# Token-major sums of squares for the input norm, and a staggered schedule for the small constants

A Trainium2 kernel in Tile, reviewed for correctness before it was run.

## The reference

~~~python
import jax, jax.numpy as jnp
from jax import lax
import numpy as np
D_MODEL = 2048
BATCH = 1
SEQ = 512
DEPTH = 1
HEAD_DIM = 64
A_Q_HEADS = 12
A_KV_HEADS = 4
A_GROUP = A_Q_HEADS // A_KV_HEADS
WINDOW = 128
BLOCK = 128
B_HEADS = 12
C_HEADS = 4
C_HEAD_DIM = 128
MEM_TOKENS = 256
N_BRANCHES = 3
A_WIDTH = A_Q_HEADS * HEAD_DIM
A_KV_WIDTH = A_KV_HEADS * HEAD_DIM
B_WIDTH = B_HEADS * HEAD_DIM
C_WIDTH = C_HEADS * C_HEAD_DIM
EPS = 1e-6
NEG = -1e30
IN_SIZES = (A_WIDTH, A_KV_WIDTH, A_KV_WIDTH, A_WIDTH,
            B_WIDTH, B_WIDTH, B_WIDTH, B_WIDTH, B_HEADS,
            C_WIDTH, C_WIDTH,
            N_BRANCHES * D_MODEL)
IN_WIDTH = sum(IN_SIZES)
IN_OFFSETS = tuple(int(o) for o in np.cumsum(IN_SIZES)[:-1])
kernel_name = "hybrid_swa_fox_memory_gated_block"
def rms_norm(x, gain):
    x32 = x.astype(jnp.float32)
    y = x32 * lax.rsqrt(jnp.mean(x32 * x32, axis=-1, keepdims=True) + EPS)
    return (y * gain.astype(jnp.float32)).astype(x.dtype)
def alibi_slopes(n_heads):
    h = jnp.arange(1, n_heads + 1, dtype=jnp.float32)
    return jnp.exp2(-8.0 * h / n_heads)
def sliding_window_attention(q, k, v, q_gain, k_gain, sinks):
    b, s, _, d = q.shape
    nb = s // BLOCK
    q = rms_norm(q, q_gain).astype(jnp.float32)
    k = rms_norm(k, k_gain).astype(jnp.float32)
    v = v.astype(jnp.float32)
    qb = q.reshape(b, nb, BLOCK, A_KV_HEADS, A_GROUP, d)
    pad = jnp.zeros((b, BLOCK, A_KV_HEADS, d), jnp.float32)
    kp = jnp.concatenate([pad, k], axis=1).reshape(b, nb + 1, BLOCK, A_KV_HEADS, d)
    vp = jnp.concatenate([pad, v], axis=1).reshape(b, nb + 1, BLOCK, A_KV_HEADS, d)
    kb = jnp.concatenate([kp[:, :-1], kp[:, 1:]], axis=2)
    vb = jnp.concatenate([vp[:, :-1], vp[:, 1:]], axis=2)
    scores = jnp.einsum('bnqkgd,bnskd->bnkgqs', qb, kb) * (d ** -0.5)
    qi = jnp.arange(BLOCK)[:, None]
    kj = jnp.arange(2 * BLOCK)[None, :]
    rel = qi + BLOCK - kj
    key_pos = jnp.arange(nb)[:, None, None] * BLOCK - BLOCK + kj[None]
    valid = (rel >= 0) & (rel < WINDOW) & (key_pos >= 0)
    slopes = alibi_slopes(A_Q_HEADS).reshape(A_KV_HEADS, A_GROUP)
    bias = -slopes[:, :, None, None] * rel.astype(jnp.float32)
    scores = jnp.where(valid[None, :, None, None], scores + bias[None, None], NEG)
    sink = sinks.astype(jnp.float32).reshape(A_KV_HEADS, A_GROUP)[None, None, :, :, None, None]
    m = jnp.maximum(jnp.max(scores, axis=-1, keepdims=True), sink)
    p = jnp.exp(scores - m)
    denom = jnp.sum(p, axis=-1, keepdims=True) + jnp.exp(sink - m)
    out = jnp.einsum('bnkgqs,bnskd->bnqkgd', p / denom, vb)
    return out.reshape(b, s, A_Q_HEADS * d)
def forgetting_attention(q, k, v, f_logit, q_gain, k_gain):
    b, s, h, d = q.shape
    nb = s // BLOCK
    q = rms_norm(q, q_gain).astype(jnp.float32)
    k = rms_norm(k, k_gain).astype(jnp.float32)
    v = v.astype(jnp.float32)
    log_f = jax.nn.log_sigmoid(f_logit.astype(jnp.float32))
    c = jnp.cumsum(log_f, axis=1).transpose(0, 2, 1)
    q_blocks = q.reshape(b, nb, BLOCK, h, d).transpose(1, 0, 2, 3, 4)
    cq_blocks = c.reshape(b, h, nb, BLOCK).transpose(2, 0, 1, 3)
    key_pos = jnp.arange(s)
    scale = d ** -0.5
    def block_fn(args):
        qb, cqb, n = args
        sc = jnp.einsum('bqhd,bshd->bhqs', qb, k) * scale + cqb[..., None] - c[:, :, None, :]
        qpos = n * BLOCK + jnp.arange(BLOCK)
        mask = key_pos[None, :] <= qpos[:, None]
        sc = jnp.where(mask[None, None], sc, NEG)
        p = jax.nn.softmax(sc, axis=-1)
        return jnp.einsum('bhqs,bshd->bqhd', p, v)
    out = lax.map(block_fn, (q_blocks, cq_blocks, jnp.arange(nb)))
    return out.transpose(1, 0, 2, 3, 4).reshape(b, s, h * d)
def memory_attention(q, mk, mv, q_gain, k_gain):
    b, s, h, d = q.shape
    q = rms_norm(q, q_gain).astype(jnp.float32)
    mk = rms_norm(mk, k_gain).astype(jnp.float32)
    sc = jnp.einsum('bthd,bmhd->bhtm', q, mk) * (d ** -0.5)
    p = jax.nn.softmax(sc, axis=-1)
    out = jnp.einsum('bhtm,bmhd->bthd', p, mv.astype(jnp.float32))
    return out.reshape(b, s, h * d)
def hybrid_layer(x, mem, norm_gain, mem_norm_gain, w_in, b_forget,
                 q_gain_a, k_gain_a, sinks_a, q_gain_b, k_gain_b, q_gain_c, k_gain_c,
                 w_mem_kv, w_branch_a, w_branch_b, w_branch_c, w_out):
    b, s, _ = x.shape
    hn = rms_norm(x, norm_gain)
    proj = hn @ w_in
    (qa, ka, va, za, qb, kb, vb, zb, fb, qc, zc, gate_logits) = jnp.split(proj, IN_OFFSETS, axis=-1)
    ya = sliding_window_attention(qa.reshape(b, s, A_Q_HEADS, HEAD_DIM),
                                  ka.reshape(b, s, A_KV_HEADS, HEAD_DIM),
                                  va.reshape(b, s, A_KV_HEADS, HEAD_DIM),
                                  q_gain_a, k_gain_a, sinks_a).astype(x.dtype)
    ua = (ya * jax.nn.silu(za)) @ w_branch_a
    yb = forgetting_attention(qb.reshape(b, s, B_HEADS, HEAD_DIM),
                              kb.reshape(b, s, B_HEADS, HEAD_DIM),
                              vb.reshape(b, s, B_HEADS, HEAD_DIM),
                              fb + b_forget, q_gain_b, k_gain_b).astype(x.dtype)
    ub = (yb * jax.nn.silu(zb)) @ w_branch_b
    mkv = rms_norm(mem, mem_norm_gain) @ w_mem_kv
    mk, mv = jnp.split(mkv, 2, axis=-1)
    mlen = mem.shape[1]
    yc = memory_attention(qc.reshape(b, s, C_HEADS, C_HEAD_DIM),
                          mk.reshape(b, mlen, C_HEADS, C_HEAD_DIM),
                          mv.reshape(b, mlen, C_HEADS, C_HEAD_DIM),
                          q_gain_c, k_gain_c).astype(x.dtype)
    uc = (yc * jax.nn.silu(zc)) @ w_branch_c
    g = jax.nn.sigmoid(gate_logits.reshape(b, s, N_BRANCHES, D_MODEL))
    y = g[:, :, 0] * ua + g[:, :, 1] * ub + g[:, :, 2] * uc
    return x + y @ w_out
def setup_inputs(seed: int = 0) -> dict:
    key = jax.random.key(seed)
    ks = jax.random.split(key, 20)
    f32 = jnp.float32
    nrm = lambda k, shape: jax.random.normal(k, shape, f32)
    return {
        "x": nrm(ks[0], (BATCH, SEQ, D_MODEL)),
        "mem": nrm(ks[1], (BATCH, MEM_TOKENS, D_MODEL)),
        "norm_gain": 1.0 + 0.02 * nrm(ks[2], (DEPTH, D_MODEL)),
        "mem_norm_gain": 1.0 + 0.02 * nrm(ks[3], (DEPTH, D_MODEL)),
        "w_in": nrm(ks[4], (DEPTH, D_MODEL, IN_WIDTH)) * D_MODEL ** -0.5,
        "b_forget": 3.0 + 0.5 * nrm(ks[5], (DEPTH, B_HEADS)),
        "q_gain_a": 1.0 + 0.02 * nrm(ks[6], (DEPTH, HEAD_DIM)),
        "k_gain_a": 1.0 + 0.02 * nrm(ks[7], (DEPTH, HEAD_DIM)),
        "sinks_a": 0.5 * nrm(ks[8], (DEPTH, A_Q_HEADS)),
        "q_gain_b": 1.0 + 0.02 * nrm(ks[9], (DEPTH, HEAD_DIM)),
        "k_gain_b": 1.0 + 0.02 * nrm(ks[10], (DEPTH, HEAD_DIM)),
        "q_gain_c": 1.0 + 0.02 * nrm(ks[11], (DEPTH, C_HEAD_DIM)),
        "k_gain_c": 1.0 + 0.02 * nrm(ks[12], (DEPTH, C_HEAD_DIM)),
        "w_mem_kv": nrm(ks[13], (DEPTH, D_MODEL, 2 * C_WIDTH)) * D_MODEL ** -0.5,
        "w_branch_a": nrm(ks[14], (DEPTH, A_WIDTH, D_MODEL)) * A_WIDTH ** -0.5,
        "w_branch_b": nrm(ks[15], (DEPTH, B_WIDTH, D_MODEL)) * B_WIDTH ** -0.5,
        "w_branch_c": nrm(ks[16], (DEPTH, C_WIDTH, D_MODEL)) * C_WIDTH ** -0.5,
        "w_out": nrm(ks[17], (DEPTH, D_MODEL, D_MODEL)) * D_MODEL ** -0.5,
    }
def reference(x, mem, norm_gain, mem_norm_gain, w_in, b_forget,
              q_gain_a, k_gain_a, sinks_a, q_gain_b, k_gain_b, q_gain_c, k_gain_c,
              w_mem_kv, w_branch_a, w_branch_b, w_branch_c, w_out):
    for layer in range(DEPTH):
        x = hybrid_layer(x, mem, norm_gain[layer], mem_norm_gain[layer], w_in[layer], b_forget[layer],
                         q_gain_a[layer], k_gain_a[layer], sinks_a[layer],
                         q_gain_b[layer], k_gain_b[layer], q_gain_c[layer], k_gain_c[layer],
                         w_mem_kv[layer], w_branch_a[layer], w_branch_b[layer], w_branch_c[layer],
                         w_out[layer])
    return x
_drawn_inputs = setup_inputs
def setup_inputs(seed=0):
    import zlib
    import numpy as np
    out = dict(_drawn_inputs(seed))
    spreads = {}
    factors = {'norm_gain': 8.0,
     'mem_norm_gain': 8.0,
     'b_forget': 2.972,
     'q_gain_a': 8.0,
     'k_gain_a': 8.0,
     'sinks_a': 200.0,
     'q_gain_b': 8.0,
     'k_gain_b': 8.0,
     'q_gain_c': 8.0,
     'k_gain_c': 8.0}
    for name, (base, spread) in spreads.items():
        noise = np.random.default_rng([zlib.crc32(name.encode()), seed]).standard_normal(out[name].shape)
        drawn = base * np.exp(spread * noise) if base else spread * noise
        out[name] = __import__('jax').numpy.asarray(drawn.astype(out[name].dtype))
    for name, factor in factors.items():
        out[name] = (out[name] * factor).astype(out[name].dtype)
    return out
~~~

## The kernel before

This version passed the check below.

Parts that the change does not touch are left out, as marked.

~~~python
import heapq
import itertools
from contextlib import ExitStack
import numpy as np
import concourse.bass as bass
import concourse.tile as tile
from concourse import mybir
from concourse._compat import with_exitstack
from concourse.masks import make_identity
F32 = mybir.dt.float32
F32R = mybir.dt.float32r
AF = mybir.ActivationFunctionType
ALU = mybir.AluOpType
AX = mybir.AxisListType
PSUM = bass.MemoryType.PSUM
P = 128
D = 2048
S = 512
M = 256
KT = D // P
NT = S // P
EPS = 1e-6
NEG = -1e30
QA, KA, VA, ZA = 0, 768, 1024, 1280
QB, KB, VB, ZB, FB = 2048, 2816, 3584, 4352, 5120
QC, ZC, GATE = 5132, 5644, 6156
UK = 2
BOFF = (0, 512, 1024, 896)
BASES_B = ((15, 24, 35.5, 46, 54, 70.5), (15, 24, 34.5, 47, 58, 71.5))
BASES_A = (12, 19, 23.5, 37.5, 43, 48.5, 52, 69.5, 73.5, 78.5, 83, 89)
BASES_C = (10, 18, 26, 34)
STEPS_B = (-11, -8, -4, -2, 0, 1, 1.5, 2.5, 3, 5, 12, 12.5, 14, 15.5)
STEPS_A = (-6, -5, 0, -1.5, 6.5, 8, 11)
STEPS_C = (-7, -5, 0.5, 1, 6.5, 8, 11)
@with_exitstack
def tile_hybrid_block(ctx, tc, xT, x, memT, mem, ng, mng, w_in, b_forget, gqa, gka, sinks, gqb, gkb, gqc, gkc,
                      w_mem, w_a, w_b, w_c, w_out, relm, out):
    nc = tc.nc
    ve, ac, po, pe, sy = nc.vector, nc.scalar, nc.gpsimd, nc.tensor, nc.sync
    cp = ctx.enter_context(tc.tile_pool(name="cp", bufs=1))
    yp = ctx.enter_context(tc.tile_pool(name="yp", bufs=1))
    wp = ctx.enter_context(tc.tile_pool(name="wp", bufs=2))
    psp = tc.tile_pool(name="ps", bufs=1, space=PSUM)
# ... lines 44 to 46 left out
    cp.tile([P, 96], F32, name="lead")
    ident = cp.tile([P, P], F32, name="ident")
    make_identity(nc, ident)
    ah = [cp.tile([P, UK, S], F32R, name=f"ah{i}", tag=f"ah{i}") for i in range(KT // UK)]
    al = [cp.tile([P, UK, S], F32R, name=f"al{i}", tag=f"al{i}") for i in range(KT // UK)]
    def place(n, name, dtype=F32):
        return yp.tile([P, 2, S], dtype, tag=f"ys{n}", name=name)
# ... lines 54 to 56 left out
            ys[br, i // 2] = place({"B": 0, "A": 3, "C": 6}[br] + i // 2, f"ys{br}{i // 2}")
        return ys[br, i // 2][:, i % 2, :]
    rstdb = cp.tile([P, S], F32, name="rstdb")
    relt = cp.tile([P, 256], F32, name="relt")
    ngt = cp.tile([P, KT], F32, name="ngt")
    mngt = cp.tile([P, KT], F32, name="mngt")
    ac.dma_start(out=ngt, in_=ng)
    gains = {}
    mhalf = cp.tile([P, 8], F32, name="mhalf")
    po.memset(mhalf, -0.5)
    ac.activation(relt[:, :8], mhalf, AF.Exp)
    def late_constants():
        sy.dma_start(out=mngt, in_=mng)
        sy.dma_start(out=bfor, in_=b_forget.partition_broadcast(P))
        sy.dma_start(out=nsink, in_=sinks.partition_broadcast(P))
        later(20, lambda: po.tensor_scalar(nsink, nsink, -1.0, None, op0=ALU.mult))
        sy.dma_start(out=relt, in_=relm)
        for name, g, d in (("qa", gqa, 64), ("ka", gka, 64), ("qb", gqb, 64), ("kb", gkb, 64), ("qc", gqc, 128), ("kc", gkc, 128)):
            t = cp.tile([P, 1], F32, name=f"g_{name}")
            for o in range(0, P, d):
                sy.dma_start(out=t[o:o + d, :], in_=g)
            if name[0] == "q":
                t2 = cp.tile([P, 1], F32, name=f"gs_{name}")
                later(20, lambda t=t, t2=t2, d=d: ve.tensor_scalar(t2, t, float(np.float32(d) ** np.float32(-0.5)), None,
                                                                   op0=ALU.mult))
                t = t2
            gains[name] = t
    nsink = cp.tile([P, 12], F32, name="nsink")
    bfor = cp.tile([P, 12], F32, name="bfor")
    rstds = cp.tile([P, 16], F32, name="rstds")
    rstd, rstd2, mrstd = rstds[:, 0:NT], rstds[:, NT:2 * NT], rstds[:, 2 * NT:2 * NT + 2]
    cq = cp.tile([P, NT, 12], F32, name="cq")
    cdram = nc.dram_tensor("c_rows", (12, S), F32, kind="Internal").ap()
    ysd = {n: nc.dram_tensor(f"ys_{n}", (k * P, S), F32, kind="Internal").ap() for n, k in (("A", 6), ("B", 6), ("C", 4))}
    gdr = [nc.dram_tensor(f"gates_{i}", (S, D), F32, kind="Internal").ap() for i in range(3)]
    yad = nc.dram_tensor("y_alpha", (D // 2, 1024), F32, kind="Internal").ap()
    cnt = [0]
    agenda, seq = [], itertools.count()
    clock = [0.0]
    def at_slot(t, f):
        heapq.heappush(agenda, (t, next(seq), f))
    def later(dt, f):
        at_slot(clock[0] + dt, f)
    def tick():
        clock[0] += 0.5
        while agenda and agenda[0][0] <= clock[0]:
            heapq.heappop(agenda)[2]()
        for c in list(chains):
# ... lines 105 to 114 left out
    class Chain:
        def __init__(self, base, steps):
            self.base = base
            self.steps = list(steps)
            chains.append(self)
        def advance(self):
            while self.steps and self.base + self.steps[0][0] <= clock[0]:
                o, takes, f = self.steps[0]
                if any(free[n] < takes.count(n) for n in takes):
                    self.base = clock[0] + 0.5 - o
                    return
                for n in takes:
                    free[n] -= 1
                self.steps.pop(0)
                f()
            if not self.steps:
                chains.remove(self)
                chain_end[0] = clock[0]
    def w_tile(which, dtype=F32R):
        return wp.tile([P, 2, 512], dtype, tag=f"w{which}", name=f"w{which}{cnt[0]}")
    def weights(r0, segs, rows):
# ... lines 136 to 138 left out
        for w, c0, cn in segs:
            if rows:
                src = w[r0:r0 + 2 * P, c0:c0 + cn].rearrange("(k p) n -> p k n", p=P)
            else:
                src = w[r0:r0 + P, c0:c0 + 2 * cn].rearrange("p (k n) -> p k n", n=cn)
            sy.dma_start(out=raw[:, :, n:n + cn], in_=src)
            n += cn
        return raw, n
# ... lines 147 to 160 left out
    def psum_pj(name):
        return ps.tile([P, 512], F32, tag="pj", bufs=4, name=name)
    class Stream:
# ... lines 164 to 173 left out
        def fetch(self, i):
            while self.fetched <= min(i, len(self.units) - 1):
                name, segs, kind, act, evac, pre, u, nu, banks = self.units[self.fetched]
                self.raw[self.fetched] = weights(u * P if kind == "mem" else u * UK * P, segs, kind != "mem")
                self.fetched += 1
        def load(self, i):
            while self.next_load <= min(i, len(self.units) - 1):
                j = self.next_load
                name, segs, kind, act, evac, pre, u, nu, banks = self.units[j]
                if pre is not None and kind != "mem":
                    pre(u)
                if j == 0:
                    self.loaded[j] = first_unit(segs)
                    self.fetched = 1
                else:
                    self.fetch(j)
                    self.loaded[j] = w_split(*self.raw.pop(j))
                    if kind == "mem":
                        pre(u)
                self.next_load += 1
        def run(self, i):
            self.load(i + 1)
            if i >= 8:
                self.fetch(i + 2)
# ... lines 198 to 200 left out
            last = u == nu - 1
            if kind == "mem":
                work = [(2 * c + t, c, 0, t) for c in range(2) for t in range(2)]
            elif last:
                work = [(b, k, k, b) for b in range(4) for k in range(UK)]
            else:
                work = [(b, k, k, b) for k in range(UK) for b in range(4)]
            todo = {}
            for b, w, k, t in work:
# ... lines 210 to 224 left out
            if i == 0:
                seqs = [[q[o] for q in seqs[4 * k:4 * k + 4]] for k in range(UK) for o in range(3)]
            done = 0
            for ops in seqs:
                for b, pb, a, m in ops:
                    todo[b] -= 1
                    pe.matmul(pb, a, m, start=b in fresh, stop=last and not todo[b])
                    fresh.discard(b)
                    done += 1
                    if last and not todo[b]:
                        evac(b, banks[b])
                    if done % 3 == 0:
                        tick()
    st = Stream()
    def act_x(u):
        return ah[u], al[u]
    tok = tc.tile_pool(name="tok", bufs=1)
    tokp = tok.__enter__()
    early = tc.tile_pool(name="early", bufs=1)
    earlyp = early.__enter__()
    acc = earlyp.tile([P, UK, S], F32, name="acc")
    def x_part(u, t, k):
        g = ngt[:, u * UK + k:u * UK + k + 1]
        ac.activation(ah[u][:, k, :], t[:, k, :], AF.Copy, scale=g)
        return lambda: ve.scalar_tensor_tensor(out=al[u][:, k, :], in0=t[:, k, :], scalar=g, in1=f32(ah[u][:, k, :]),
                                               op0=ALU.mult, op1=ALU.subtract)
    def first_unit(segs):
        (w, c0, n), = segs
        raw, h, l = w_tile("a", F32), w_tile("b"), w_tile("c")
        t = earlyp.tile([P, UK, S], F32, tag="xraw", bufs=3, name="xraw0")
        res = []
        for k in range(UK):
            sy.dma_start(out=t[:, k, :], in_=xT[k * P:(k + 1) * P, :])
            sy.dma_start(out=raw[:, k, :n], in_=w[k * P:(k + 1) * P, c0:c0 + n])
        for k in range(UK):
            hi, lo = h[:, k, :], l[:, k, :]
            low = x_part(0, t, k)
            ve.tensor_copy(hi[:, :n], raw[:, k, :n])
            ve.tensor_sub(lo[:, :n], raw[:, k, :n], f32(hi[:, :n]))
            low()
            res.append((hi, lo, n))
        later(1, lambda: ac.activation(acc, t, AF.Square))
        return res
    def load_x(u):
        if u == 0:
            return
        t = earlyp.tile([P, UK, S], F32, tag="xraw", bufs=3, name=f"xraw{u}")
        sy.dma_start(out=t, in_=xT[u * UK * P:(u + 1) * UK * P, :].rearrange("(k p) n -> p k n", p=P))
        for k in range(UK):
            x_part(u, t, k)()
        sq = earlyp.tile([P, UK, S], F32, tag="xsq", bufs=2, name=f"xsq{u}")
        def square():
            ac.activation(sq, t, AF.Square)
            po.tensor_tensor(acc, acc, sq, op=ALU.add)
        later(1.5, square)
    def x_norm():
        ones = earlyp.tile([P, 2], F32, name="ones")
        po.memset(ones, 1.0)
        b = sbank("x_ss")
        ve.tensor_tensor(acc[:, 0, :], acc[:, 0, :], acc[:, 1, :], op=ALU.add)
        for t in range(NT):
            pe.matmul(b[:, 2 * t:2 * t + 2], acc[:, 0, t * P:(t + 1) * P], ones, start=(t == 0), stop=(t == NT - 1))
        v = earlyp.tile([P, NT], F32, name="v_x")
        ve.tensor_scalar(v, b[:, :2 * NT].rearrange("p (t c) -> p t c", c=2)[:, :, 0], 1.0 / D, EPS, op0=ALU.mult, op1=ALU.add)
        power(rstd, v, NT)
        later(2, lambda: ve.scalar_tensor_tensor(out=rstd2, in0=rstd, scalar=1.0 / 64, in1=rstd, op0=ALU.mult, op1=ALU.mult))
    def x_rows():
        bb = earlyp.tile([P, NT, P], F32, name="rstd_cols")
        ve.tensor_copy(bb, rstd.unsqueeze(2).to_broadcast([P, NT, P]))
        rb = sbank("rstd_rows")
        for t in range(NT):
            pe.matmul(rb[:, t * P:(t + 1) * P], bb[:, t, :], ident, start=(t == 0), stop=(t == NT - 1))
        ve.tensor_copy(rstdb, rb)
    def power(out_ap, v, n):
        po.tensor_tensor(out_ap, v, mhalf[:, :n], op=ALU.pow)
    def mem_norm(t0):
        ss = earlyp.tile([P, 2, 2], F32, name="ss_m")
        def load(t, c):
            r = earlyp.tile([P, 1024], F32, tag="xtok", bufs=2, name=f"xt{t}{c}")
            sy.dma_start(out=r, in_=mem[t * P:(t + 1) * P, c * 1024:(c + 1) * 1024])
            later(10, lambda: ac.activation(r, r, AF.Square, accum_out=ss[:, t, c:c + 1]))
        def finish():
            v = earlyp.tile([P, 2], F32, name="v_m")
            ve.tensor_tensor(v, ss[:, :, 0], ss[:, :, 1], op=ALU.add)
            ve.tensor_scalar(v, v, 1.0 / D, EPS, op0=ALU.mult, op1=ALU.add)
            power(mrstd, v, 2)
        for k in range(4):
            at_slot(t0 + 6 * k, lambda k=k: load(k // 2, k % 2))
        at_slot(t0 + 32, finish)
    def qk_tile(name, tag, n, bufs):
        return tokp.tile([P, NT, n], F32, tag=tag, bufs=bufs, name=name)
    def normalise(t, nh, hd, name, wait, bare=None):
        n = nh * hd
        r = cp.tile([P, 3, 8], F32, tag="nr", bufs=4, name=f"nr_{name}")
        ss, v, rs = (r[:, i, :nh] for i in range(3))
        tv = t.rearrange("p (h d) -> p h d", d=hd)
        def square():
            j = tokp.tile([P, 512], F32, tag="sc", bufs=2, name=f"sq_{name}")
            ac.activation(j[:, :n], t, AF.Square)
            later(1, lambda: mean(j))
        def mean(j):
            ve.tensor_reduce(ss, j[:, :n].rearrange("p (h d) -> p h d", d=hd), axis=AX.X, op=ALU.add)
            ve.tensor_scalar(v, ss, 1.0 / hd if bare is None else rstd2[:, bare:bare + 1], EPS, op0=ALU.mult, op1=ALU.add)
            power(rs, v, nh)
        def scale():
            if bare is not None:
                ve.tensor_scalar(rs, rs, rstd[:, bare:bare + 1], None, op0=ALU.mult)
            ve.tensor_tensor(tv, tv, rs.unsqueeze(2).to_broadcast([P, nh, hd]), op=ALU.mult)
        later(wait, square)
        later(wait + 3, scale)
    toks = {}
    klt, kcnt = [], [0]
    def evac_qk(key, tag, n, hd, bufs, scale=rstd, nt=NT, after=None, wait=0.5):
        nh = n // hd
        state = {}
        def f(b, pb, c0=0):
            if after is not None:
                after(b, pb)
            if b == 0:
                state["t"] = tokp.tile([P, nt, n], F32, tag=tag, bufs=bufs, name=f"t_{key}")
            t = state["t"]
            if scale is None:
                ac.copy(t[:, b, :], pb[:, c0:c0 + n])
            else:
                ac.activation(t[:, b, :], pb[:, c0:c0 + n], AF.Copy, scale=scale[:, b:b + 1])
            normalise(t[:, b, :], nh, hd, f"{key}{b}", wait, b if scale is None else None)
            if b == nt - 1:
                toks[key] = t
        return f
    def evac_v(key, nh):
        state = {}
        def f(b, pb, c0=0):
            if b == 0:
                state["v"] = tokp.tile([P, NT, nh, P], F32R, tag="V", bufs=1, name=f"V_{key}")
            v = state["v"]
            n = nh * 64
            src = pb[:, c0:c0 + n].rearrange("p (h d) -> p h d", d=64)
            ac.activation(v[:, b, :, 0:64], src, AF.Copy, scale=rstd[:, b:b + 1])
            ve.scalar_tensor_tensor(out=v[:, b, :, 64:128], in0=src, scalar=rstd[:, b:b + 1],
                                    in1=f32(v[:, b, :, 0:64]), op0=ALU.mult, op1=ALU.subtract)
            if b == NT - 1:
                toks[key] = v
        return f
    fl = cp.tile([P, NT, 12], F32, name="fl")
    def evac_f(b, pb):
        ve.scalar_tensor_tensor(out=fl[:, b, :], in0=pb[:, 384:396], scalar=rstd[:, b:b + 1], in1=bfor,
                                op0=ALU.mult, op1=ALU.add)
        if b == NT - 1:
            later(5, forget)
    def forget():
        def T(n):
            return earlyp.tile([P, NT * 12], F32, name=f"f_{n}")
# ... lines 377 to 395 left out
    def forget_rows(lfv):
# ... lines 397 to 401 left out
        rows = earlyp.tile([12, S], F32, name="f_rows")
        ve.tensor_copy(rows, tp[:12, :])
        zero = earlyp.tile([12, S], F32, name="f_zero")
        po.memset(zero, 0.0)
        cr = earlyp.tile([12, S], F32, name="f_cum")
# ... lines 407 to 419 left out
    def tbank(name):
        return ps.tile([P, 512], F32, tag="T", bufs=2, name=name)
    def sbank(name):
        return ps.tile([P, 512], F32, tag="S", bufs=2, name=name)
    def avbank(name):
        return ps.tile([P, 512], F32, tag="T", bufs=2, name=name)
# ... lines 426 to 430 left out
    def q_stack(tb, half, g, name, n=S):
        q = at.p.tile([P, S], F32R, tag="Q", bufs=3, name=name)
# ... lines 433 to 437 left out
    def k_stack(tb, half, g, name):
        kh = at.p.tile([P, S], F32R, tag="KH", bufs=3, name=name)
# ... lines 440 to 446 left out
        return kh, kl
    def split(dst_hi, dst_lo, src):
        ac.copy(dst_hi, src)
        def low():
# ... lines 451 to 453 left out
    def pv_out(av, dst, half, name):
        def copy():
            tmp = tokp.tile([P, 512], F32, tag="sc", bufs=2, name=name)
# ... lines 457 to 469 left out
    def head_B(h, kv):
        s = {}
        def s1(i):
            q, kh, kl, v, hv, cb = kv()
            if i == 0:
                s["p"] = at.p.tile([P, 1280], F32, tag="P", bufs=2, name=f"pB{h}")
                s["den"] = cp.tile([P, 16], F32, tag="den", bufs=2, name=f"denB{h}")
# ... lines 477 to 489 left out
        def sb(i):
            n = (i + 1) * P
            bi = at.p.tile([P, S], F32, tag="bias", bufs=2, name=f"biB{h}_{i}")
# ... lines 493 to 496 left out
        def s2(g):
            p = s["p"]
            if g == 0:
                s["hi"] = at.p.tile([P, 1280], F32R, tag="PH", bufs=1, name=f"phB{h}")
                s["lo"] = at.p.tile([P, 1280], F32R, tag="PL", bufs=1, name=f"plB{h}")
# ... lines 502 to 529 left out
    def head_A(h, kv):
        s = {}
        def s1(pr):
            q, kh, kl, v, hv = kv()
            if pr == 0:
                bi = s["bi"] = at.p.tile([P, S], F32, tag="bias", bufs=2, name=f"biA{h}")
                po.tensor_scalar(bi[:, :256], relt, -float(slopes[h]), None, op0=ALU.mult)
                p = at.p.tile([P, 1280], F32, tag="P", bufs=2, name=f"pA{h}")
                s["den"] = cp.tile([P, 16], F32, tag="den", bufs=2, name=f"denA{h}")
# ... lines 539 to 553 left out
        def s2(g):
            pv = s["p"]
            if g == 0:
                s["hi"] = at.p.tile([P, 1280], F32R, tag="PH", bufs=1, name=f"phA{h}")
                s["lo"] = at.p.tile([P, 1280], F32R, tag="PL", bufs=1, name=f"plA{h}")
# ... lines 559 to 582 left out
    def head_C(h, kv):
        s = {}
        def s1(pr):
            qh, ql, kh, kl, vh, vl = kv()
            if pr == 0:
                p = at.p.tile([P, 1280], F32, tag="P", bufs=2, name=f"pC{h}")
                s["den"] = cp.tile([P, 16], F32, tag="den", bufs=2, name=f"denC{h}")
# ... lines 590 to 604 left out
        def s2(j):
            pv = s["p"]
            if j == 0:
                s["hi"] = at.p.tile([P, 1280], F32R, tag="PH", bufs=1, name=f"phC{h}")
                s["lo"] = at.p.tile([P, 1280], F32R, tag="PL", bufs=1, name=f"plC{h}")
# ... lines 610 to 635 left out
    def heads_B(part):
        cache = {}
        def prep(pr, which):
            if which == "q":
                cb = at.p.tile([P, 2, S], F32, tag="cb", bufs=2, name=f"cb{part}{pr}")
# ... lines 641 to 646 left out
            f, g = (q_stack, "qb") if which == "q" else (k_stack, "kb")
            cache[pr, which] = [f(tb, e, gains[g], f"{which}B{part}{pr}{e}") for e in range(2)]
            later(1, lambda: release("T"))
        def mk(hl):
            def kv():
                q, k = cache[hl // 2, "q"][hl % 2], cache[hl // 2, "k"][hl % 2]
                return q, k[0], k[1], toks[f"vB{part}"], hl, cache[hl // 2, "c"][:, hl % 2, :]
            pre = [(STEPS_B[0], ["T", "Q", "Q", "cb"], lambda: prep(hl // 2, "q")),
                   (STEPS_B[1], ["T", "KH", "KH", "KL", "KL"], lambda: prep(hl // 2, "k"))] if hl % 2 == 0 else []
            return pre + head_B(part * 6 + hl, kv)
        return [mk(hl) for hl in range(6)]
    def heads_A():
        qc_, kc_ = {}, {}
        def prep_q(h):
            part, pr = h // 6, (h % 6) // 2
            tq = heads_T(toks[f"qA{part}"], pr * P, NT, f"tqA{h}")
            qc_[h // 2] = [q_stack(tq, e, gains["qa"], f"qA{h}{e}") for e in range(2)]
            later(1, lambda: release("T"))
        def prep_k(g):
            tk = heads_T(toks["kA"], (g // 2) * P, NT, f"tkA{g}")
            kc_[g] = k_stack(tk, g % 2, gains["ka"], f"kA{g}")
            later(1, lambda: release("T"))
        def mk(h):
# ... lines 670 to 676 left out
    def heads_C():
        cache = {}
        def prep_q(h):
            tq = heads_T(toks[f"qC{h // 2}"], (h % 2) * P, NT, f"tqC{h}")
            qh = at.p.tile([P, S], F32R, tag="Q", bufs=3, name=f"qhC{h}")
            ql = at.p.tile([P, S], F32R, tag="Q", bufs=3, name=f"qlC{h}")
            ac.activation(qh, tq, AF.Copy, scale=gains["qc"])
            later(1, lambda: ve.scalar_tensor_tensor(out=ql, in0=tq, scalar=gains["qc"], in1=f32(qh),
                                                     op0=ALU.mult, op1=ALU.subtract))
            cache["q", h] = (qh, ql)
            later(1, lambda: release("T"))
        def prep_k(h):
            tk = heads_T(toks["mk"], h * P, 2, f"tkC{h}")
            kh = at.p.tile([P, S], F32R, tag="KH", bufs=3, name=f"khC{h}")
            kl = at.p.tile([P, S], F32R, tag="KH", bufs=3, name=f"klC{h}")
            ac.activation(kh[:, :M], tk[:, :M], AF.Copy, scale=gains["kc"])
            later(1, lambda: ve.scalar_tensor_tensor(out=kl[:, :M], in0=tk[:, :M], scalar=gains["kc"],
                                                     in1=f32(kh[:, :M]), op0=ALU.mult, op1=ALU.subtract))
            cache["k", h] = (kh[:, :M], kl[:, :M])
            later(1, lambda: release("T"))
        def mk(h):
            def kv():
                return cache["q", h] + cache["k", h] + toks["mv"]
            return [(STEPS_C[0], ["T", "Q", "Q"], lambda: prep_q(h)), (STEPS_C[1], ["T", "KH", "KH"], lambda: prep_k(h))] + head_C(h, kv)
        return [mk(h) for h in range(4)]
    def two(f, g, split_at):
        def e(b, pb):
            f(b, pb, 0)
            g(b, pb, split_at)
        return e
    def b_chunks(part):
        c = part * 384
        st.add(f"qB{part}", [(w_in, QB + c, 384)], "tok", act_x, KT,
               evac_qk(f"qB{part}", "tq", 384, 64, 2, **({} if part else {"scale": None, "wait": 12})),
               None if part else load_x)
        segs = [(w_in, KB + c, 384)] + ([] if part else [(w_in, FB, 12)])
        st.add(f"kB{part}", segs, "tok", act_x, KT, evac_qk(f"kB{part}", "tk", 384, 64, 1, after=None if part else evac_f))
        st.add(f"vB{part}", [(w_in, VB + c, 384)], "tok", act_x, KT, evac_v(f"vB{part}", 6))
    b_chunks(0)
    n_p1 = len(st.units)
    b_chunks(1)
    n_p2 = len(st.units)
    for part in range(2):
        st.add(f"qA{part}", [(w_in, QA + part * 384, 384)], "tok", act_x, KT, evac_qk(f"qA{part}", "tq", 384, 64, 2))
    st.add("kvA", [(w_in, KA, 512)], "tok", act_x, KT, two(evac_qk("kA", "tk", 256, 64, 1), evac_v("vA", 4), 256))
    n_p3 = len(st.units)
    mact = {}
# ... lines 724 to 728 left out
    def mem_acts(u):
        t = tokp.tile([P, 512], F32, tag="sc", bufs=2, name=f"mraw{u}")
        tv = t.rearrange("p (k n) -> p k n", k=UK)
        sy.dma_start(out=tv, in_=memT[u * UK * P:(u + 1) * UK * P, :].rearrange("(k p) n -> p k n", p=P))
        hl = place(6 + u % 2, f"mhl{u}", F32R)
        h, l = (hl[:, i, :].rearrange("p (k n) -> p k n", k=UK) for i in range(2))
        mact[u] = (h, l)
        def part(k):
            g = mngt[:, u * UK + k:u * UK + k + 1]
            ac.activation(h[:, k, :], tv[:, k, :], AF.Copy, scale=g)
            later(0.5, lambda: ve.scalar_tensor_tensor(out=l[:, k, :], in0=tv[:, k, :], scalar=g, in1=f32(h[:, k, :]),
                                                       op0=ALU.mult, op1=ALU.subtract))
        for k in range(UK):
            if u == 0:
                part(k)
            else:
                later(1 + 0.5 * k, lambda k=k: part(k))
    ev_mk = evac_qk("mk", "tkC", 512, 128, 1, scale=mrstd, nt=2, wait=3)
    mvs = {}
    def evac_m(b, pb):
# ... lines 749 to 752 left out
        if t == 0:
            mvs["v"] = tokp.tile([P, 2, 2, 512], F32R, tag="VC", bufs=1, name="V_C")
        v = mvs["v"]
        ac.activation(v[:, 0, t, :], pb, AF.Copy, scale=mrstd[:, t:t + 1])
        ve.scalar_tensor_tensor(out=v[:, 1, t, :], in0=pb, scalar=mrstd[:, t:t + 1], in1=f32(v[:, 0, t, :]),
                                op0=ALU.mult, op1=ALU.subtract)
        if t == 1:
            toks["mv"] = (v[:, 0], v[:, 1])
    ev_c = [evac_qk(f"qC{i}", "tq", 256, 128, 2) for i in range(2)]
    zorder = (("B", 0), ("B", 2), ("B", 4), ("A", 0), ("A", 2), ("A", 4), ("C", 0), ("C", 2))
    zcol = {"A": ZA, "B": ZB, "C": ZC}
    def evac_z(c):
        state, mul = {}, []
        def f(b, pb):
# ... lines 767 to 770 left out
            if e == 0:
                state[b] = (at.p.tile([P, 2, S], F32, tag="cb", bufs=2, name=f"z{br}{i}") if c < 2
# ... lines 773 to 799 left out
    NP = KT // 2
    ax, ay = {}, {}
    FIRST = (("P1", 0, 0), ("P5", 1, 1), ("P6", 2, 3), ("P4", 3, 2))
    SECOND = (("P2", 1, 0), ("P7", 0, 2), ("P3", 2, 1))
# ... lines 804 to 811 left out
    def blocks(xs):
        return xs.rearrange("p k (t n) -> p (k t) n", t=2)
    def parts(hi, lo, src, dt=0.5):
        ac.copy(hi, src)
        later(dt, lambda: ve.tensor_tensor(lo, src, f32(hi), op=ALU.subtract))
    def x_tiles(u, name):
        ax[u] = tuple(cp.tile([P, 4, 256], F32R, tag=f"a{p}{u}", name=f"x{p}{name}{u}") for p in "hl")
        return ax[u]
    def y_tiles(u, name):
        ay[u] = tuple(gp[0].tile([P, 3, 256], F32R, tag=f"b{p}{u}", name=f"y{p}{name}{u}") for p in "hl")
# ... lines 822 to 841 left out
    class Late:
# ... lines 843 to 845 left out
        def step(self, what, i):
            while self.done[what] <= min(i, len(self.units) - 1):
                getattr(self.units[self.done[what]], what)()
                self.done[what] += 1
        def run(self, lo, hi):
            for i in range(lo, hi):
                self.step("load", i + 3)
# ... lines 853 to 858 left out
    def raw_tile():
        wcnt[0] += 1
        return gp[0].tile([P, 4, 512], F32, tag="raw", bufs=3, name=f"rawl{wcnt[0]}")
    def halves():
        n = wcnt[0]
        return ((w_tile("a"), w_tile("c")), (w_tile("b"), gp[0].tile([P, 2, 512], F32R, tag="wd", bufs=2, name=f"wd{n}")))
# ... lines 865 to 869 left out
    class Product:
        def __init__(self, dram, c, u, second, tags, banks, done, pre=None):
            self.dram, self.c, self.u, self.second, self.tags = dram, c, u, second, tags
            self.banks, self.done, self.pre = banks, done, pre
        def load(self):
            w, c, k = self.dram, self.c, 2 * self.u * P
            if self.pre is not None:
# ... lines 877 to 907 left out
        def run(self):
# ... lines 909 to 911 left out
            for n, (m, xa, wa) in enumerate(SECOND if self.second else FIRST):
                hi, lo = self.w[wa]
                for t in range(2):
                    if u == 0:
                        self.banks[m, t] = gp[1].tile([P, 512], F32, tag=self.tags[n], name=f"{m}_{wcnt[0]}_{t}")
# ... lines 917 to 922 left out
    TAGS = ("b0", "b1", "b2", "b3")
    class Blocks:
        def __init__(self, w, c, tags, finish, resid=None):
            self.w, self.c, self.tags, self.finish, self.resid = w, c, tags, finish, resid
            self.R, self.X, self.P5, self.banks = {}, {}, {}, {}
# ... lines 928 to 941 left out
        def first_1(self, m, t, o):
# ... lines 943 to 952 left out
            elif m == "P4":
                sub(c21, c21, o)
                if self.resid is not None:
                    R, X = self.R, self.X
# ... lines 957 to 1017 left out
    def gates(gi, cpair):
        c = cpair * 1024
        def finish(h, t, r):
            def fin():
                ac.activation(r, r, AF.Sigmoid)
# ... lines 1023 to 1033 left out
    BR = (("B", w_b, 3, 1, 0), ("A", w_a, 3, 0, 3), ("C", w_c, 2, 2, 6))
    y_split = {}
    y_acc = {}
    def plan_ys():
        def one(br, p, q):
            xs = place(3 + q % 2, f"y{br}{p}")
            fetch_x(xs, p, ysd[br])
            def two():
                h = cp.tile([P, UK, S], F32R, tag=f"ah{q}", name=f"ysh{q}")
                l = cp.tile([P, UK, S], F32R, tag=f"al{q}", name=f"ysl{q}")
# ... lines 1044 to 1050 left out
    class Branch:
        def __init__(self, cg, bi, p, banks, g):
            self.cg, self.bi, self.p, self.banks, self.g = cg, bi, p, banks, g
        def load(self):
            br, w, npair, gi, base = BR[self.bi]
            self.raw = raw_tile()
# ... lines 1057 to 1073 left out
        def run(self):
# ... lines 1075 to 1077 left out
            if first:
                self.banks["tags"] = tags = TAGS[2 * (ucnt[0] % 2):][:2]
                for b in range(4):
                    self.banks[b] = gp[1].tile([P, 512], F32, tag=tags[b // 2], name=f"u{br}{self.cg}_{b}")
# ... lines 1082 to 1116 left out
    def flip(cg, y, tags):
        def pair(q):
            u = 2 * cg + q
            banks = []
            for j in range(2):
                bank = gp[1].tile([P, 512], F32, tag=tags[q if cg < 3 else 1], name=f"yt{u}_{j}")
                for b in range(4):
                    pe.transpose(bank[:, b * P:(b + 1) * P], y[b][:, (2 * q + j) * P:(2 * q + j + 1) * P], ident)
                banks.append(bank)
            later(0.5, lambda: out(u, banks))
        def out(u, banks):
# ... lines 1128 to 1132 left out
            def sums():
# ... lines 1134 to 1137 left out
                if cg < 3:
                    sy.dma_start(out=yad[u * P:(u + 1) * P, :].rearrange("p (k n) -> p k n", n=256), in_=xa)
                parts(*y_tiles(u, "y"), xb[:, 0:3, :], 1)
                if cg == 3:
# ... lines 1142 to 1145 left out
    for cg in range(4):
        for bi, (br, w, npair, gi, base) in enumerate(BR):
            banks, g = {}, {}
            for p in range(npair):
                late.units.append(Branch(cg, bi, p, banks, g))
    n_branch = len(late.units)
    def outputs(cpair, tags):
        c = cpair * 1024
        cols = slice(c, c + 1024)
        def finish(h, t, r):
            (ac if h else sy).dma_start(out=out[tiles_of(t)[h], cols].rearrange("p (a n) -> p a n", a=2), in_=r)
        return Blocks(w_out, c, [[TAGS[i] for i in g] for g in tags], finish, resid=x)
    left = outputs(0, ((3, 0, 1, 2), (0, 1, 2)))
    right = outputs(1, ((3, 1, 0, 2), (3, 1, 0)))
# ... lines 1160 to 1167 left out
    right.plan(1, right.second_2, lambda u: right.load_resid() if u == 0 else None)
    def run(lo, hi):
        for k in range(lo, hi):
            st.run(k)
    manual = tc.manual_schedule(engines={mybir.EngineType.PE, mybir.EngineType.DVE, mybir.EngineType.Activation, mybir.EngineType.Pool})
    manual.__enter__()
    wz = earlyp.tile([P, S], F32R, name="wz")
    ve.memset(rstdb, 0.0)
    ve.tensor_copy(wz, rstdb)
    wb = tbank("warm_up")
    for _ in range(5):
        pe.matmul(wb, wz[:, :P], wz, start=True, stop=True)
    st.load(1)
    at_slot(20, late_constants)
    at_slot(36.5, x_norm)
    run(0, 8)
    mem_norm(clock[0] + 4)
    later(20, x_rows)
    run(8, n_p1)
    early.__exit__(None, None, None)
    atp = tc.tile_pool(name="at", bufs=1)
    at.p = atp.__enter__()
    for e in range(2):
        kt = at.p.tile([P, S], F32R, name=f"kl{e}", tag=f"kl{e}")
        po.memset(f32(kt[64:128, :]), 0.0)
        klt.append(kt)
    plan(BASES_B[0], heads_B(0))
    run(n_p1, n_p2)
    plan(BASES_B[1], heads_B(1))
    run(n_p2, n_p3)
    plan(BASES_A, heads_A())
    run(n_p3, n_p4)
    plan(BASES_C, heads_C())
    k = n_p4
    while k < n_p5 - 8 and (chains or k < n_p4 + 10 or clock[0] < chain_end[0] + 1.5):
        run(k, k + 1)
        k += 1
    assert not chains
    atp.__exit__(None, None, None)
    tok.__exit__(None, None, None)
    with tc.tile_pool(name="gp", bufs=1) as pool:
        gp.append(pool)
        plan_x(4 * (n_p5 - k))
        run(k, n_p5)
        psp.__exit__(None, None, None)
        with tc.tile_pool(name="pl", bufs=2, space=PSUM) as pool:
            gp.append(pool)
            late.run(0, n_gates - 8)
            plan_ys()
            late.run(n_gates - 8, len(late.units))
            flush()
        manual.__exit__(None, None, None)
_NAMES = ["xT", "x", "memT", "mem", "ng", "mng", "w_in", "b_forget", "gqa", "gka", "sinks", "gqb", "gkb", "gqc", "gkc",
          "w_mem", "w_a", "w_b", "w_c", "w_out", "relm"]
def kernel(**inputs):
    import concourse.bacc as bacc
    from concourse.bass_utils import run_bass_kernel_spmd
    def layer(n):
        return np.asarray(inputs[n])[0]
    xi, mi = layer("x"), layer("mem")
    rel = np.arange(P)[:, None] + P - np.arange(2 * P)[None, :]
    relm = np.where((rel >= 0) & (rel < P), rel, 1e33).astype(np.float32)
    vals = {
        "xT": xi.T, "x": xi, "memT": mi.T, "mem": mi,
        "ng": layer("norm_gain").reshape(KT, P).T, "mng": layer("mem_norm_gain").reshape(KT, P).T,
        "w_in": layer("w_in"), "b_forget": layer("b_forget").reshape(1, 12), "sinks": layer("sinks_a").reshape(1, 12),
        "gqa": layer("q_gain_a").reshape(64, 1), "gka": layer("k_gain_a").reshape(64, 1),
        "gqb": layer("q_gain_b").reshape(64, 1), "gkb": layer("k_gain_b").reshape(64, 1),
        "gqc": layer("q_gain_c").reshape(128, 1), "gkc": layer("k_gain_c").reshape(128, 1),
        "w_mem": layer("w_mem_kv"), "w_a": layer("w_branch_a"), "w_b": layer("w_branch_b"), "w_c": layer("w_branch_c"),
        "w_out": layer("w_out"), "relm": relm,
    }
    nc = bacc.Bacc("TRN2", target_bir_lowering=False, num_devices=1, dynamic_dma_scratch_size=1024)
    arrays, args = {}, {}
    for n in _NAMES:
        a = np.ascontiguousarray(vals[n])
        arrays[f"in_{n}_dram"] = a
        args[n] = nc.dram_tensor(f"in_{n}_dram", a.shape, mybir.dt.from_np(a.dtype), kind="ExternalInput").ap()
    out = nc.dram_tensor("out_0_dram", (S, D), F32, kind="ExternalOutput").ap()
# ... lines 1247 to 1251 left out
~~~

## The change

The change computes the input's per-token sum of squares from token-major loads of `x`, using ScalarE's accumulator output, as was already done for `mem`. This removes the Pool adds and the matmul reduction over `acc`. The two norms now share `square_sums` and `root`. The constant and gain loads move from one burst at slot 20 to single steps three slots apart from slot 40, so that they do not crowd the weight stream.

~~~diff
--- before.py
+++ after.py
@@ -65,23 +65,25 @@
     mhalf = cp.tile([P, 8], F32, name="mhalf")
     po.memset(mhalf, -0.5)
     ac.activation(relt[:, :8], mhalf, AF.Exp)
     def late_constants():
-        sy.dma_start(out=mngt, in_=mng)
-        sy.dma_start(out=bfor, in_=b_forget.partition_broadcast(P))
-        sy.dma_start(out=nsink, in_=sinks.partition_broadcast(P))
-        later(20, lambda: po.tensor_scalar(nsink, nsink, -1.0, None, op0=ALU.mult))
-        sy.dma_start(out=relt, in_=relm)
-        for name, g, d in (("qa", gqa, 64), ("ka", gka, 64), ("qb", gqb, 64), ("kb", gkb, 64), ("qc", gqc, 128), ("kc", gkc, 128)):
+        def gain(name, g, d):
             t = cp.tile([P, 1], F32, name=f"g_{name}")
             for o in range(0, P, d):
                 sy.dma_start(out=t[o:o + d, :], in_=g)
             if name[0] == "q":
                 t2 = cp.tile([P, 1], F32, name=f"gs_{name}")
-                later(20, lambda t=t, t2=t2, d=d: ve.tensor_scalar(t2, t, float(np.float32(d) ** np.float32(-0.5)), None,
-                                                                   op0=ALU.mult))
+                later(8, lambda: ve.tensor_scalar(t2, t, float(np.float32(d) ** np.float32(-0.5)), None, op0=ALU.mult))
                 t = t2
             gains[name] = t
+        steps = [lambda: sy.dma_start(out=bfor, in_=b_forget.partition_broadcast(P))]
+        steps += [lambda a=a: gain(*a) for a in (("qb", gqb, 64), ("kb", gkb, 64))]
+        steps += [lambda: sy.dma_start(out=nsink, in_=sinks.partition_broadcast(P)),
+                  lambda: sy.dma_start(out=relt, in_=relm), lambda: sy.dma_start(out=mngt, in_=mng),
+                  lambda: po.tensor_scalar(nsink, nsink, -1.0, None, op0=ALU.mult)]
+        steps += [lambda a=a: gain(*a) for a in (("qa", gqa, 64), ("ka", gka, 64), ("qc", gqc, 128), ("kc", gkc, 128))]
+        for i, f in enumerate(steps):
+            later(3 * i, f)
     nsink = cp.tile([P, 12], F32, name="nsink")
     bfor = cp.tile([P, 12], F32, name="bfor")
     rstds = cp.tile([P, 16], F32, name="rstds")
     rstd, rstd2, mrstd = rstds[:, 0:NT], rstds[:, NT:2 * NT], rstds[:, 2 * NT:2 * NT + 2]
@@ -241,9 +243,8 @@
     tok = tc.tile_pool(name="tok", bufs=1)
     tokp = tok.__enter__()
     early = tc.tile_pool(name="early", bufs=1)
     earlyp = early.__enter__()
-    acc = earlyp.tile([P, UK, S], F32, name="acc")
     def x_part(u, t, k):
         g = ngt[:, u * UK + k:u * UK + k + 1]
         ac.activation(ah[u][:, k, :], t[:, k, :], AF.Copy, scale=g)
         return lambda: ve.scalar_tensor_tensor(out=al[u][:, k, :], in0=t[:, k, :], scalar=g, in1=f32(ah[u][:, k, :]),
@@ -262,33 +263,32 @@
             ve.tensor_copy(hi[:, :n], raw[:, k, :n])
             ve.tensor_sub(lo[:, :n], raw[:, k, :n], f32(hi[:, :n]))
             low()
             res.append((hi, lo, n))
-        later(1, lambda: ac.activation(acc, t, AF.Square))
         return res
     def load_x(u):
         if u == 0:
             return
         t = earlyp.tile([P, UK, S], F32, tag="xraw", bufs=3, name=f"xraw{u}")
         sy.dma_start(out=t, in_=xT[u * UK * P:(u + 1) * UK * P, :].rearrange("(k p) n -> p k n", p=P))
         for k in range(UK):
             x_part(u, t, k)()
-        sq = earlyp.tile([P, UK, S], F32, tag="xsq", bufs=2, name=f"xsq{u}")
-        def square():
-            ac.activation(sq, t, AF.Square)
-            po.tensor_tensor(acc, acc, sq, op=ALU.add)
-        later(1.5, square)
-    def x_norm():
-        ones = earlyp.tile([P, 2], F32, name="ones")
-        po.memset(ones, 1.0)
-        b = sbank("x_ss")
-        ve.tensor_tensor(acc[:, 0, :], acc[:, 0, :], acc[:, 1, :], op=ALU.add)
-        for t in range(NT):
-            pe.matmul(b[:, 2 * t:2 * t + 2], acc[:, 0, t * P:(t + 1) * P], ones, start=(t == 0), stop=(t == NT - 1))
-        v = earlyp.tile([P, NT], F32, name="v_x")
-        ve.tensor_scalar(v, b[:, :2 * NT].rearrange("p (t c) -> p t c", c=2)[:, :, 0], 1.0 / D, EPS, op0=ALU.mult, op1=ALU.add)
-        power(rstd, v, NT)
-        later(2, lambda: ve.scalar_tensor_tensor(out=rstd2, in0=rstd, scalar=1.0 / 64, in1=rstd, op0=ALU.mult, op1=ALU.mult))
+    def square_sums(src, t, c, ss):
+        r = earlyp.tile([P, 1024], F32, tag="xtok", bufs=4, name=f"xt{t}{c}")
+        sy.dma_start(out=r, in_=src[t * P:(t + 1) * P, c * 1024:(c + 1) * 1024])
+        later(6, lambda: ac.activation(r, r, AF.Square, accum_out=ss[:, t, c:c + 1]))
+    def root(ss, out_ap, n):
+        v = earlyp.tile([P, n], F32, name=f"v_{n}")
+        ve.tensor_tensor(v, ss[:, :, 0], ss[:, :, 1], op=ALU.add)
+        ve.tensor_scalar(v, v, 1.0 / D, EPS, op0=ALU.mult, op1=ALU.add)
+        power(out_ap, v, n)
+    def x_norm(t0):
+        ss = earlyp.tile([P, NT, 2], F32, name="ss_x")
+        for n in range(2 * NT):
+            at_slot(t0 + 3 * n, lambda n=n: square_sums(x, n // 2, n % 2, ss))
+        at_slot(t0 + 6 * NT + 5, lambda: root(ss, rstd, NT))
+        at_slot(t0 + 6 * NT + 7, lambda: ve.scalar_tensor_tensor(out=rstd2, in0=rstd, scalar=1.0 / 64, in1=rstd, op0=ALU.mult,
+                                                                 op1=ALU.mult))
     def x_rows():
         bb = earlyp.tile([P, NT, P], F32, name="rstd_cols")
         ve.tensor_copy(bb, rstd.unsqueeze(2).to_broadcast([P, NT, P]))
         rb = sbank("rstd_rows")
@@ -298,20 +298,11 @@
     def power(out_ap, v, n):
         po.tensor_tensor(out_ap, v, mhalf[:, :n], op=ALU.pow)
     def mem_norm(t0):
         ss = earlyp.tile([P, 2, 2], F32, name="ss_m")
-        def load(t, c):
-            r = earlyp.tile([P, 1024], F32, tag="xtok", bufs=2, name=f"xt{t}{c}")
-            sy.dma_start(out=r, in_=mem[t * P:(t + 1) * P, c * 1024:(c + 1) * 1024])
-            later(10, lambda: ac.activation(r, r, AF.Square, accum_out=ss[:, t, c:c + 1]))
-        def finish():
-            v = earlyp.tile([P, 2], F32, name="v_m")
-            ve.tensor_tensor(v, ss[:, :, 0], ss[:, :, 1], op=ALU.add)
-            ve.tensor_scalar(v, v, 1.0 / D, EPS, op0=ALU.mult, op1=ALU.add)
-            power(mrstd, v, 2)
         for k in range(4):
-            at_slot(t0 + 6 * k, lambda k=k: load(k // 2, k % 2))
-        at_slot(t0 + 32, finish)
+            at_slot(t0 + 4 * k, lambda k=k: square_sums(mem, k // 2, k % 2, ss))
+        at_slot(t0 + 24, lambda: root(ss, mrstd, 2))
     def qk_tile(name, tag, n, bufs):
         return tokp.tile([P, NT, n], F32, tag=tag, bufs=bufs, name=name)
     def normalise(t, nh, hd, name, wait, bare=None):
         n = nh * hd
@@ -706,9 +697,9 @@
         return e
     def b_chunks(part):
         c = part * 384
         st.add(f"qB{part}", [(w_in, QB + c, 384)], "tok", act_x, KT,
-               evac_qk(f"qB{part}", "tq", 384, 64, 2, **({} if part else {"scale": None, "wait": 12})),
+               evac_qk(f"qB{part}", "tq", 384, 64, 2, **({} if part else {"scale": None, "wait": 25})),
                None if part else load_x)
         segs = [(w_in, KB + c, 384)] + ([] if part else [(w_in, FB, 12)])
         st.add(f"kB{part}", segs, "tok", act_x, KT, evac_qk(f"kB{part}", "tk", 384, 64, 1, after=None if part else evac_f))
         st.add(f"vB{part}", [(w_in, VB + c, 384)], "tok", act_x, KT, evac_v(f"vB{part}", 6))
@@ -1177,14 +1168,13 @@
     wb = tbank("warm_up")
     for _ in range(5):
         pe.matmul(wb, wz[:, :P], wz, start=True, stop=True)
     st.load(1)
-    at_slot(20, late_constants)
-    at_slot(36.5, x_norm)
-    run(0, 8)
-    mem_norm(clock[0] + 4)
-    later(20, x_rows)
-    run(8, n_p1)
+    at_slot(40, late_constants)
+    x_norm(20)
+    at_slot(56, x_rows)
+    mem_norm(60)
+    run(0, n_p1)
     early.__exit__(None, None, None)
     atp = tc.tile_pool(name="at", bufs=1)
     at.p = atp.__enter__()
     for e in range(2):
~~~

## The check

The check is the build for the chip, then a run in the instruction-level simulator with its race detector on. The run must end, and the outputs must be finite and agree with the reference within bounds. The ways it can end:

A. it passes
B. a data race: two accesses to the same memory (SBUF, PSUM or DRAM) that nothing orders, a PSUM bank conflict among them
C. a semaphore race: a wait that different increments can meet, or an increment or clear that is not ordered with a wait and can change what the wait sees
D. deadlock or hang: instructions wait on each other for ever, whether the build finds the cycle, the simulator stops, or the run times out
E. NaN or inf turns up in an output or on the way
F. wrong values: finite, but they differ from the reference by more than the check allows
G. a read of memory that was never written or still holds another tile's data, or an access out of bounds
H. the build refuses the kernel: no space, an operand or instruction that the hardware rules do not allow, or a check of the builder such as low-precision accumulation
I. the chip stops the program with an error

## The review, before the run

**Clock.** A token unit issues 24 matmuls and ticks every third, so it takes 4 slots. A chunk of 8 units takes 32 slots, and `run(0, n_p1)` ends near slot 96.

**Sums for `x`.**
- Loads are issued at 20 + 3n for n = 0..7, the last at 41. Squares follow 6 slots later, the last at 47.
- `root` runs at 49 and `rstd2` at 51.
- Load n+4 (32 + 3n) comes after square n (26 + 3n), so `bufs=4` of `xtok` cannot stall for ever.
- `ss[:, t, c:c + 1]` covers 4 × 2 columns, and each is written before `root` adds them. Token `t*P + p` lands in `rstd[p, t]`, as before.

**Readers of `rstd` and `rstd2`.**
- Evacuation of `qB0` starts near 28.5. With `"wait": 25`, its squares come at 53.5, its means at 54.5 and its scales at 56.5, all after 51.
- `x_rows` at 56 and the `kB0` evacuation near 60.5 also come later. Safe.

**`mem` norm.** Loads run from 60 to 72, squares from 66 to 78, and `root` is at 84. All of it precedes `early.__exit__` near 96. Safe.

**Space.** `acc` (4 KiB) and two `xsq` (8 KiB) leave, and two more `xtok` (8 KiB) arrive. The early pool shrinks by 4 KiB per partition. The `S` PSUM bank `x_ss` is gone too. The names `xt{t}{c}` repeat for `x` and `mem`, but the explicit tag governs the slots.

**Constants.**
- `bfor` is loaded at 40 and first read by `evac_f` near 60.5.
- `nsink` is loaded at 49 and negated at 58.
- `relt` (52) and `mngt` (55) are used much later.
- `gains["qb"]` and `gains["kb"]` exist by 46, while the first `heads_B` prep is near 100. The timing is safe.

**Least trust: the scaled query gains.** The old code bound its values at creation: `lambda t=t, t2=t2, d=d: ve.tensor_scalar(t2, t, ...)`. The new `gain` has `later(8, lambda: ve.tensor_scalar(t2, t, ...))`, and the next line is `t = t2`.

`t` and `t2` are cells of the same call of `gain`. The lambda runs eight slots later, after the call has returned, so it looks up `t` then and finds `t2`. What is emitted is `tensor_scalar(t2, t2, d**-0.5)`.

Making `gain` a function gives each gain its own cells, but it does not protect against the reassignment inside that call. `later` only pushes onto the heap, so nothing runs the lambda before `t = t2`.

The DMA fills `g_qb`, which no instruction then reads. `gs_qb` has no writer before this instruction. It is a uniquely named tile in `cp`, the first pool opened, so its slot held no earlier tile's data. The read near slot 51 therefore takes never-written bytes, which the simulator holds as NaN. No semaphore can help, because no producer exists for Tile to wait on.

The same happens for `gs_qa` (69) and `gs_qc` (75). These tiles are the per-partition scales passed as `gains["qb"]`, `gains["qa"]` and `gains["qc"]`. Every query stack depends on them, then the scores, the softmax and `out`. Key gains are unaffected, because they skip the `if name[0] == "q"` branch.

The symptom may be reported as an unwritten read or as NaN at that instruction. The cause is the read of a tile that nothing wrote. Restoring `lambda t=t` or returning `t2` under another name would cure it.

**Order and races.** Apart from that, all SBUF and PSUM accesses go through tiles whose writers Tile tracks. No raw semaphore is touched, and no new cycle over slots was found.

Chances: A 2%, B 1%, C 0.5%, D 2%, E 41%, F 1.5%, G 50%, H 1.5%, I 0.5%.

Forecast: G

## The result

The version read memory that it had not written, or went out of bounds.

~~~text
RuntimeError: Attempt to read data for sbuf tensor gs_qb_575 (id: 95) accessed memory that's uninitialized
~~~

## The repair

A later version passed the same check. Against the failing version:

~~~diff
--- before.py
+++ after.py
@@ -66,19 +66,19 @@
     po.memset(mhalf, -0.5)
     ac.activation(relt[:, :8], mhalf, AF.Exp)
     def late_constants():
         def gain(name, g, d):
             t = cp.tile([P, 1], F32, name=f"g_{name}")
             for o in range(0, P, d):
                 sy.dma_start(out=t[o:o + d, :], in_=g)
             if name[0] == "q":
                 t2 = cp.tile([P, 1], F32, name=f"gs_{name}")
-                later(8, lambda: ve.tensor_scalar(t2, t, float(np.float32(d) ** np.float32(-0.5)), None, op0=ALU.mult))
+                later(8, lambda t=t, t2=t2: ve.tensor_scalar(t2, t, float(np.float32(d) ** np.float32(-0.5)), None, op0=ALU.mult))
                 t = t2
             gains[name] = t
         steps = [lambda: sy.dma_start(out=bfor, in_=b_forget.partition_broadcast(P))]
         steps += [lambda a=a: gain(*a) for a in (("qb", gqb, 64), ("kb", gkb, 64))]
         steps += [lambda: sy.dma_start(out=nsink, in_=sinks.partition_broadcast(P)),
                   lambda: sy.dma_start(out=relt, in_=relm), lambda: sy.dma_start(out=mngt, in_=mng),
                   lambda: po.tensor_scalar(nsink, nsink, -1.0, None, op0=ALU.mult)]
         steps += [lambda a=a: gain(*a) for a in (("qa", gqa, 64), ("ka", gka, 64), ("qc", gqc, 128), ("kc", gkc, 128))]
         for i, f in enumerate(steps):
~~~

## Why

**The fault.** The new helper `gain(name, g, d)` makes a tile `t` (`g_{name}`) and fills it by DMA. For a query gain it then makes `t2` (`gs_{name}`) and defers the scaling:

`later(8, lambda: ve.tensor_scalar(t2, t, float(np.float32(d) ** np.float32(-0.5)), None, op0=ALU.mult))`

The next line is `t = t2`. The lambda holds no value of `t`; it looks the name up when it is called. `later` only pushes the function onto the `agenda` heap, and `tick` pops it eight slots later. By then `gain` has returned and its `t` is the tile `gs_{name}`.

The instruction emitted is therefore `tensor_scalar(t2, t2, ...)`. Its output and its input are the same tile.

**Order of events for `qb`.**
1. `late_constants` runs at slot 40 and schedules step i at `3 * i` slots after that.
2. The step for `("qb", gqb, 64)` has index 1, so `gain` runs at 43. It issues the two DMAs into `g_qb`, pushes the lambda, rebinds `t` and sets `gains["qb"]` to the `gs_qb` tile.
3. At 51 the lambda runs and reads `gs_qb`. No earlier instruction has written that tile, because the lambda's own instruction is meant to be its first writer.

The tool reports "accessed memory that's uninitialized" for `gs_qb_575`. Of the three query gains, `qb` is the first to be scaled. The same arithmetic puts `gs_qa` at 69 and `gs_qc` at 75, so those reads come later. That `qa` and `qc` would have stopped the run in the same way follows from the code and was not run.

**Why the version before was sound.** Its lambda read `lambda t=t, t2=t2, d=d: ...`. The default arguments took their values before `t = t2`. They guarded against the loop variables changing, and also against this rebinding. Moving the body into a function gives each gain its own variables, which removes the first need but not the second.

**The repair.** The single changed line is `later(8, lambda t=t, t2=t2: ve.tensor_scalar(...))`. The default `t=t` is evaluated when the lambda is made, while `t` is still the `g_{name}` tile that the DMA fills. The input is again a written tile, and the dependency on the DMA can be tracked. This cures the fault: the scaled gain is computed from the loaded gain, and the later version passes the whole check.

The default `t2=t2` is not needed, since `t2` is not rebound inside one call. Leaving `d` unbound is harmless for the same reason. A version with `t=t` alone is not run.

The rest of the change is the same in both versions: `square_sums`, `root`, `x_norm(20)`, `mem_norm(60)`, `"wait": 25` and the three-slot spacing. The passing version keeps all of it, so none of it caused the failure.

**What is not settled.** The message names the tensor but not the instruction that read it. That it is the `tensor_scalar` is inferred from the code, and the one-line repair supports it strongly.

## On a chip

The fault would do harm on a chip: the loaded query gains would never reach the result, and each query gain would be whatever bytes lay in its `gs_` tile, scaled by `d ** -0.5`. This rests on the code alone. Nothing shown says what unwritten SBUF holds on a chip, so the outputs could be finite and wrong or could be NaN.

## The review in hindsight

The review named the cause and the right letter. The deciding step was to compare the new lambda with the old `lambda t=t, t2=t2, d=d` and then to read on to `t = t2`. With that came the observation that "`later` only pushes onto the heap", so the lookup must follow the rebinding. It also noted that a helper function gives each gain its own variables without protecting against a reassignment inside the call.

Its slot numbers, 51 for `qb`, 69 for `qa` and 75 for `qc`, follow from the steps list.

The split between an unwritten read and NaN, 50% to 41%, reflected doubt about how the simulator would report the read rather than about the fault. Of its two suggested cures, the default argument is in the repair. Keeping `t2` under another name is not run.

## What to carry to other kernels

When deferred code is refactored, check every name a lambda uses against all later assignments to that name in the enclosing function, not only against loop variables. Dropping a default argument such as `t=t` changes the lambda's operand if the name is rebound to another value between the lambda's creation and its run. For each deferred instruction, write out the operands it will have when it is emitted, and check that each input tile has a writer that comes before the instruction.
